# A change to a kernel

A Trainium2 kernel in raw Bass. Each change is traced through the code before it is run; then its result is given, and at the end why.

## The inputs

From the reference program:

~~~python
D_MODEL = 1024
BATCH = 1
SEQ = 256
DEPTH = 2
HEAD_DIM = 64
MIX_WIDTH = D_MODEL
N_HEADS_A = (MIX_WIDTH // 2) // (2 * HEAD_DIM)
DV_A = 2 * HEAD_DIM
N_HEADS_B = (MIX_WIDTH // 2) // HEAD_DIM
DILATED_PATTERNS = ((128, 1), (512, 4), (2048, 16))
N_HEADS_C = (MIX_WIDTH // 2) // HEAD_DIM
MOBA_BLOCK = 256
MOBA_TOPK = 3
MOBA_Q_CHUNK = 16
N_HEADS_D = (MIX_WIDTH // 2) // HEAD_DIM
FORGET_BIAS_INIT = 4.0
Q_BLOCK = 128
NUM_BUCKETS = 32
MAX_DISTANCE = 128
N_BIAS_HEADS = max(N_HEADS_A + N_HEADS_B, N_HEADS_C)
D_FF = -(-8 * D_MODEL // (3 * 256)) * 256
LN_EPS = 1e-5
DEEPNORM_ALPHA = (2 * DEPTH) ** 0.25
DEEPNORM_BETA = (8 * DEPTH) ** -0.25
ATTN_SCALE = HEAD_DIM ** -0.5
AB_SIZES = [N_HEADS_A * 2 * HEAD_DIM, N_HEADS_A * 2 * HEAD_DIM, N_HEADS_A * DV_A,
            N_HEADS_B * HEAD_DIM, N_HEADS_B * HEAD_DIM, N_HEADS_B * HEAD_DIM]
CD_SIZES = [N_HEADS_C * HEAD_DIM] * 3 + [N_HEADS_D * HEAD_DIM] * 3 + [N_HEADS_D]
IN_AB = sum(AB_SIZES)
NA_KH = 8
def setup_inputs(seed=0):
    out = dict(first_inputs(seed))
    for name, value in second_inputs(seed + 1).items():
        if name != "x":
            out[name + "_2"] = value
    return out
def setup_inputs(seed=0):
    import zlib
    import numpy as np
    out = dict(_drawn_inputs(seed))
    spreads = {}
    factors = {'b_ada': 3.955,
     'diff_subln_g': 8.0,
     'forget_b': 32.056,
     'b_ada_2': 2.797,
     'norm_g_2': 8.0,
     'qk_norm_g_2': 8.0,
     'na_rpb_2': 8.0,
     'wa_sink_2': 8.0}
    for name, (base, spread) in spreads.items():
        noise = np.random.default_rng([zlib.crc32(name.encode()), seed]).standard_normal(out[name].shape)
        drawn = base * np.exp(spread * noise) if base else spread * noise
        out[name] = jnp.asarray(drawn.astype(out[name].dtype))
    for name, factor in factors.items():
        out[name] = (out[name] * factor).astype(out[name].dtype)
    return out
~~~

## The kernel

This version passes the check below. Parts that the changes do not touch are left out, as marked.

~~~python
from contextlib import ExitStack
import numpy as np
import concourse.bass as bass
from concourse import mybir
F32 = mybir.dt.float32
F32R = mybir.dt.float32r
ALU = mybir.AluOpType
ACT = mybir.ActivationFunctionType
AX = mybir.AxisListType
P = 128
D = 1024
NT = D // P
T = 256
# ... lines 14 to 16 left out
HD = 64
# ... lines 18 to 24 left out
SCALE = HD ** -0.5
LAMBDA_INIT = 0.8 - 0.6
NA_H = 8
RPB_H, RPB_W = 15, 31
NEG = -1e30
BIAS_L = 384
# ... lines 31 to 34 left out
NA_ROWS, NA_WIDTH = 7, 128
NA_LINE = 2 * NA_H * NA_ROWS * NA_WIDTH
T5_COPIES = 16
def shape_constants():
# ... lines 39 to 42 left out
    half = np.arange(P) // HD
# ... lines 44 to 87 left out
    def __init__(self, sem, credit=0):
        self.sem, self.total, self.credit = sem, credit, credit
    def take(self, n):
        at = self.total
# ... lines 92 to 104 left out
def each(eng, lo, hi, unroll, body, chain=None, links=0):
    for s in range(lo, hi):
        body(At(None, s, 1, 1))
class Chain:
    def __init__(self, eng, sem):
        self.eng, self.sem, self.k, self.reg, self.per = eng, sem, 0, None, 0
# ... lines 111 to 119 left out
    def wait(self, k):
        self.eng.wait_ge(self.sem, self.reg * self.per + k if self.reg is not None else k)
    def link(self, ins):
        self.wait(self.mark(ins))
class Chunk:
    def __init__(self, n, kind, weight, k0, kt, c0, cw, order):
        self.n, self.kind, self.weight = n, kind, weight
# ... lines 127 to 131 left out
class Stage:
    def __init__(self, kind, *, ada=None, bias=None, bias_in=None, chunks=None, diff=None,
                 first=None, gain=None, gain_b=None, gate=None, groups=None, h_wait=None, half=None, hidden=None,
                 hi=None, host=None, items=None, koff=None, ktile=None, last_ln=None, layer=None, hosted=None,
                 mm=None, n=None, name=None, nblk=None, need=None, normed=None, o_wait=None, out=None, pairs=None,
                 q_in=None, qoff=None, qtile=None, ready=None, rmm=None, ro=None, root=None, rows=None, sums=None, scale=None,
                 shift=None, silu=None, sink=None, sq=None, steps=None, take=None, unroll=None, vblk=None,
                 vcol=None, vrow=None, vw=None, what=None, x=None, x_out=None, a32=None, halves=None, sub=None):
        self.kind, self.ada, self.bias, self.bias_in = kind, ada, bias, bias_in
        self.chunks, self.diff, self.first, self.gain, self.gain_b = chunks, diff, first, gain, gain_b
        self.gate, self.groups, self.h_wait, self.half, self.hidden = gate, groups, h_wait, half, hidden
        self.hi, self.host, self.items, self.koff, self.ktile = hi, host, items, koff, ktile
        self.last_ln, self.layer, self.hosted, self.mm, self.n = last_ln, layer, hosted, mm, n
        self.name, self.nblk, self.need, self.normed, self.o_wait, self.out = name, nblk, need, normed, o_wait, out
        self.pairs, self.q_in, self.qoff, self.qtile, self.ready = pairs, q_in, qoff, qtile, ready
        self.rmm, self.ro, self.root, self.rows, self.sums, self.scale = rmm, ro, root, rows, sums, scale
# ... lines 148 to 159 left out
        self.chunks, self.host, self.grp = chunks, host, grp
# ... lines 161 to 174 left out
def _build(nc, ctx, a, c, out):
    def sem(name):
        return ctx.enter_context(nc.semaphore(name))
    def sb(name, shape, dt=F32):
        return ctx.enter_context(nc.sbuf_tensor(name, shape, dt))
    X = sb("X", [P, NT, 2 * T])
# ... lines 181 to 188 left out
    ident = sb("ident", [P, P])
    ones = sb("ones", [P, P])
    head_sum = sb("head_sum", [P, 32])
    rotate = sb("rotate", [P, P])
    SILU_C = sb("silu_c", [P, 24])
    C_COLS = sb("c_cols", [P, 24])
# ... lines 195 to 197 left out
    E_COLS = sb("head_gain_cols", [P, 9])
# ... lines 199 to 202 left out
    SINK = sb("sink", [P, 16])
# ... lines 204 to 207 left out
    NSINK = sb("neg_sink", [P, 16])
    MX = sb("min_part", [P, 4])
    NM = sb("neg_max", [P, 4])
# ... lines 211 to 216 left out
    def region(name, shape, dt=F32, at=None):
        size = 4 * int(np.prod(shape[1:]))
        if at is None:
            at = used["at"]
            used["at"] = at + (size + 31) // 32 * 32
        return nc.alloc_sbuf_tensor_at(name, shape, dt, offset=at)
    AH = region("hidden_hi", [P, NF, 2 * T], F32R)
    AL = region("hidden_lo", [P, NF, 2 * T], F32R)
    used["at"] = base
    QB = region("q", [P, 8, 2 * T])
    KB = region("k", [P, 8, 2 * T])
    VB = region("v", [P, 4 * 640])
    PR = region("probs", [P, 4, 512])
    PT = region("probs_turned", [P, 4, 4, P])
    BT = region("bias", [P, 4096])
    o_at = used["at"]
    OF = region("o_diff", [P, 4, T])
    COS = region("cos", [P, T], at=o_at)
    SIN = region("sin", [P, T], at=o_at + 4 * T)
    dup = [region(f"dup{k}", [P, P], at=o_at + 8 * T + 4 * P * k) for k in range(2)]
    CAUSAL = region("causal", [P, T])
    NEIGH = region("neighbour", [P, T])
    WINDOW = region("window", [P, 2, T])
# ... lines 240 to 246 stand in the diff
    T5MASK = region("t5_mask", [N_T5, BIAS_L])
    T5ROW = region("t5_rows", [N_T5, BIAS_L])
    RPB = region("rpb_rows", [NA_H, 2, NA_ROWS, NA_WIDTH])
    LROW = region("lambda_rows", [P, 4, HD])
    LPROD = region("lambda_prod", [P, 2, HD])
    FRAW = region("forget_raw", [P, KC, 8])
    assert used["at"] <= nc.sbuf_usable_end
    OUTR = XIN
# ... lines 255 to 264 left out
    BANK = [ctx.enter_context(nc.psum_tensor(f"bank{b}", [P, 512], F32)) for b in range(8)]
    PAIR = [(BANK[0], BANK[1]), (BANK[2], BANK[3])]
    B_T, B_STAT, B_ADA = (BANK[4], BANK[5]), BANK[6], BANK[7]
    B_O = (BANK[6], BANK[7])
    t5_dram = nc.dram_tensor("t5_skew", (T5_COPIES, N_T5, BIAS_L), F32, kind="Internal").ap()
    na_lines = nc.dram_tensor("na_lines", (2 * NA_H, NA_ROWS * NA_WIDTH), F32, kind="Internal").ap()
    na_dram = nc.dram_tensor("na_skew", (64, NA_LINE), F32, kind="Internal").ap()
    landed = [sem(f"chunk_landed{i}") for i in range(RAW)]
    hi_done = sem("hi_done")
    lo_done = (sem("lo_done_even"), sem("lo_done_odd"))
    piece_used = Tally(sem("piece_used"), SPLIT)
    ada_used, ada_sum, ada_out = sem("ada_used"), sem("ada_sum"), sem("ada_out")
# ... lines 277 to 283 stand in the diff
    lam_sum, lam_exp = sem("lambda_sums"), sem("lambda_exp")
    h_ready = Tally(sem("h_ready"), 2)
    mod_src, mod_hi, mod_t2 = Tally(sem("mod_src")), Tally(sem("mod_hi")), Tally(sem("mod_t2"), 2)
# ... lines 287 to 307 left out
    credited = [piece_used, ev_act, ev_dve, h_ready, mod_t2, act32, stat_mm, act_ready,
                 exp_done, copied, o_done, qn_read]
    CHUNKS, PIECES, GROUPS, ADA = [], [], [], []
    W = {"ada": [a["w_ada"][0], a["w_ada"][1], a["w_ada_2"][0], a["w_ada_2"][1]]}
# ... lines 312 to 314 left out
    def chunk(kind, w, k0, kt, c0, cw=CW, order=None):
        ch = Chunk(len(CHUNKS), kind, w, k0, kt, c0, cw, order)
# ... lines 317 to 334 left out
        m, at = ch.order
# ... lines 336 to 338 left out
        ch = chunk("a", view(W["ada"][m]), AK * (k % AG), AK, AW * (k // AG), AW, order=(m, k // AG))
# ... lines 340 to 346 left out
    ROUNDS = ((8, 9, 12), (10, 11, 4, 5), (6, 7, 0, 1), (2, 3))
# ... lines 348 to 363 left out
        kind = it.what[0]
# ... lines 365 to 373 left out
    def need(ada, last):
        n = sum(ADA_CHUNKS[:ada]) + D // CW * (last + 1)
        assert n <= len(ADA), (n, len(ADA))
        return n // AG
    def mod(kind, ada, shift, scale, n, gain=None, gain_b=None, last_ln=False):
        s = add(kind, ada=ada, shift=shift, scale=scale, n=n, gain=gain, gain_b=gain_b, last_ln=last_ln,
                need=None if last_ln else need(ada, max(shift, scale)))
        if kind != "mod":
# ... lines 382 to 388 left out
        if not last_ln:
            s.src = mod_src.take(8) if kind != "mod" else None
            s.hi, s.t2, s.h = (t.take(8) for t in (mod_hi, mod_t2, h_ready))
    def ffn(w_in, w_out, n, ada, gate, half, hosted, first):
        steps, host = [], hosted
        for s in range(NF // 2):
            g = chunk("g", view(w_in), 0, KC, CW * s)
            a1 = ada_chunk() if host and len(ADA) < sum(ADA_CHUNKS) else None
            u = chunk("g", view(w_in), 0, KC, DFF + CW * s)
            steps.append(Step(g=g, u=u, host=a1, gg=group("act"), ug=group("dve")))
        done = len(ADA) if steps[-1].host is None and host else None
# ... lines 400 to 402 left out
        for m in range(4):
            cs = [chunk("g", view(w_out), k, min(KC, NF - k), CW * m) for k in range(0, NF, KC)]
            groups.append(Rows(chunks=cs, host=ada_chunk() if steps[-1].host and m < 3 else None,
                               grp=group("dve")))
        add("proj", n=n, groups=groups, ada=ada, gate=gate, half=half, hidden=True, first=first,
            ready=act_ready.total, x_out=x_ready.take(1),
            need=need(ada, gate))
    def w_out(w, n, ada, gate, first, hosted):
        groups = [Rows(chunks=[chunk("g", view(w), 0, KC, CW * m)], host=ada_chunk() if m < hosted else None,
                       grp=group("dve")) for m in range(4)]
        all_hosted = len(ADA) if ada == 3 else None
        add("proj", hosted=all_hosted, n=n, groups=groups, ada=ada, gate=gate, half=False, hidden=False, first=first,
            ready=o_done.total, x_out=x_ready.take(1),
            need=need(ada, gate))
    def qkv(w, items, n, hosted, q_n, layer):
        st = add("qkv", n=n, items=[], ready=h_ready.total, first=n == T, layer=layer)
        for c0, what in items:
# ... lines 420 to 426 left out
        st.done = ev_act.total
        if layer >= 2:
            st.sq, st.sums, st.root, st.rstd = qn_sq.take(13), qn_sums.take(13), qn_root.take(4), qn_rstd.take(4)
            st.rows = {t: q_n if t < 8 else n for t in range(13)}
# ... lines 431 to 436 left out
        st.hosted = len(ADA)
        state.update(q_in=st.done, normed=None, hosted=st.hosted)
    def heads(qtile, ktile, vcol, out, bias, sink=None, diff=False, nblk=lambda qt: 4, qoff=0, koff=0, vblk=0,
              vrow=640, vw=P):
        return [Half(n=0, p=p, qt=qt, nb=nblk(qt), q=qtile(p), k=ktile(p), qoff=qoff, koff=koff, vblk=vblk,
                     vcol=vcol(p), vw=vw, vrow=vrow, bias=bias and (lambda hh, p=p, qt=qt: bias(p, hh, qt)),
                     sink=None if sink is None else sink(p), diff=diff, out=out(p))
                for p in range(4) for qt in range(2)]
    def attention(halves, sub=None):
        s = add("attn", halves=halves, sub=sub, **state)
        s.bias_in = bias_in.total
        for n, h in enumerate(halves):
# ... lines 449 to 451 left out
            h.sk = sink_done.take(2) if h.sink is not None else None
# ... lines 453 to 456 left out
        for n, h in enumerate(halves):
# ... lines 458 to 460 left out
        at = 0
# ... lines 462 to 464 left out
    def causal_heads(q, k, vcol, out_tile, bias, diff=False):
        return heads(lambda p: q + p, lambda p: k + p, lambda p: vcol + P * p, lambda p: out_tile + p, bias,
                     diff=diff, nblk=lambda qt: qt + 1, vrow=D)
# ... lines 468 to 472 left out
    add("setup")
    ada_run(8)
    mod("mod", 0, 0, 1, T)
# ... lines 476 to 482 stand in the diff
    w_out(a["w_o"][0], T, 0, 2, True, 4)
    mod("ln", 0, 3, 4, T, gain=0, gain_b=32)
    ffn(a["w_ffn_in"][0], a["w_ffn_out"][0], T, 0, 5, False, True, True)
    mod("ln", 1, 0, 1, T, gain=8, gain_b=40)
# ... lines 487 to 493 stand in the diff
    FORGET = PLAN[-1].halves[8:]
    w_out(a["w_o"][1], T, 1, 2, True, 3)
    mod("ln", 1, 3, 4, T, gain=16, gain_b=48)
    ffn(a["w_ffn_in"][1], a["w_ffn_out"][1], T, 1, 5, False, True, True)
    mod("ln", 1, 0, 0, T, gain=24, gain_b=56, last_ln=True)
    for l in range(DEPTH):
        last = l == DEPTH - 1
        n = 2 * T
        mod("rms", 2 + l, 0, 1, n, gain=64 + 24 * l)
        ffn(a["w_ffn_up_2"][l, 0], a["w_ffn_down_2"][l, 0], n, 2 + l, 2, True, True, False)
        mod("rms", 2 + l, 3, 4, n, gain=64 + 24 * l + 8)
# ... lines 505 to 521 left out
        mod("rms", 2 + l, 6, 7, n2, gain=64 + 24 * l + 16)
        ffn(a["w_ffn_up_2"][l, 1], a["w_ffn_down_2"][l, 1], n2, 2 + l, 8, True, True, False)
    add("finish")
    assert len(ADA) == sum(ADA_CHUNKS), len(ADA)
# ... lines 526 to 533 left out
        ch = p.chunk
# ... lines 535 to 547 left out
    def wait_slot(eng, at, f):
        if f(at.u).n < RAW:
            return
        before = lambda s: CHUNKS[f(s).n - RAW]
        if before(at.u).kind == "g":
            wait_split(eng, at, lambda s: before(s).pieces[-2])
            if at.reg is not None:
                eng.sem_inc(sp_waited, 1)
# ... lines 556 to 558 left out
        if at.reg is not None:
            eng.sem_inc(sp_waited, 1)
# ... lines 561 to 563 left out
    def wait_apart(eng, on, value, count):
        eng.wait_ge(on, value)
        eng.sem_inc(count, 1)
    block = ctx.enter_context(nc.Block())
    @block.sync
    def _(sp):
        def load(at, f):
            ch = f(at.u)
            wait_slot(sp, at, f)
            src = ch.weight[:, ch.k0:ch.k0 + ch.kt, bass.ds(at(lambda s: f(s).c0), ch.cw)]
            sp.dma_start(raw_ap(ch.n, ch.kt, ch.cw), src).then_inc(landed[ch.n % RAW], 16)
# ... lines 575 to 586 left out
        def bias(s, part, parts):
# ... lines 588 to 593 left out
            if s.what == "t5":
                h0, n = s.rows
                tiles = [(CAUSAL[:, :], c["neg_causal"])]
                for r in range(0, P, T5_COPIES):
                    src = bass.AP(t5_dram.tensor, h0 * BIAS_L + P - 1 - r,
                                  [[N_T5 * BIAS_L - 1, T5_COPIES], [BIAS_L, n], [1, T]])
                    tiles.append((BT[r:r + T5_COPIES, 0:n * T].rearrange("p (h k) -> p h k", h=n), src))
            else:
                tiles, row = [], NA_ROWS * NA_WIDTH
                for q in range(4):
                    half, qt = q % 2, q // 2
                    for h in range(NA_H):
                        src = bass.AP(na_dram.tensor, (s.layer * NA_H + h) * row + (3 - q) * NA_WIDTH + 63,
                                      [[NA_LINE - 1, 64], [NA_WIDTH, 4], [1, 64]])
                        dst = BT[64 * half:64 * half + 64, 512 * h + T * qt:512 * h + T * qt + T]
                        tiles.append((dst.rearrange("p (i k) -> p i k", i=4), src))
                if part == 0:
                    for dst, src in ((SPREAD, c["head_spread"]), (COS[:, :], c["cos"]), (SIN[:, :], c["sin"]),
                                     (dup[0][:, :], c["dup0"]), (dup[1][:, :], c["dup1"])):
                        sp.dma_start(dst, src).then_inc(spread_in, 16)
                tiles += [(NEIGH[:, :], c["neg_neighbour"]), (WINDOW[:, :, :].rearrange("p q k -> p (q k)"), c["neg_window"])]
            for dst, src in tiles[len(tiles) * part // parts:len(tiles) * (part + 1) // parts]:
                sp.dma_start(dst, src).then_inc(bias_in.sem, 16)
        for s, after in zip(PLAN, PLAN[1:] + [None]):
# ... lines 618 to 641 left out
    def _(pool):
        chain = Chain(pool, pool_chain)
        def const(dst, src):
            pool.dma_start(dst, src).then_inc(const_in, 16)
        def setup():
            for t in credited:
                pool.sem_inc(t.sem, t.credit)
# ... lines 649 to 663 left out
            for l in range(2):
                src = RPB[:, l, :, :].rearrange("h i w -> h (i w)")
                pool.dma_start(na_lines[l * NA_H:(l + 1) * NA_H, :], src).then_inc(skew_out, 16)
            pool.dma_start(FRAW[:, :, :], view(a["w_in_cd"][0])[:, :, 3 * D:3 * D + 8]).then_inc(fg_in, 16)
# ... lines 668 to 689 left out
        for s in PLAN:
            if s.kind == "setup":
                setup()
            elif s.kind in ("mod", "ln", "rms") and not s.last_ln:
# ... lines 694 to 698 left out
                    pool.dma_start(sel, c["neg_select"].rearrange("h (a p) -> h a p", a=8)).then_inc(fg_sel, 16)
                pool.wait_ge(fg_cum, 2)
                pool.dma_start(CUMS[1], CUMS[0]).then_inc(fg_sel, 16)
# ... lines 702 to 707 stand in the diff
    def _(pe):
        closed, one = {"at": 0}, At(None, 0, 1, 1)
        def mm(o, w, x, start, stop):
# ... lines 711 to 715 left out
        def ada(at, f):
# ... lines 717 to 721 left out
        def sum_rows(g):
            nv = vectors(ADA[AG * g])
# ... lines 724 to 726 left out
            for j in range(AW // P):
                for v in range(nv):
                    ins = mm(B_ADA[:, j * nv + v:j * nv + v + 1],
                             ACC[:, g % 2, v, j * P:(j + 1) * P], ones[:, 0:1], True, True)
# ... lines 731 to 736 left out
        def features(at, f, grp, kt_all, k_base, xh, xl, n, width=2, left=None, ready=None, hook=None):
            ch = f(at.u)
            for i, pc in enumerate(ch.pieces):
# ... lines 740 to 766 left out
        def modulated(last):
            return lambda kk: pe.wait_ge(h_ready.sem, last - NT + kk + 1)
        def qk_norm(s, i, j):
            for what in QK_AT.get((i, j), ()):
# ... lines 771 to 779 left out
                elif kind in ("spread", "rope", "dup"):
                    pe.wait_ge(qn_read.sem, s.take[what] - 1)
                    o = B_T[s.take[what] % 2]
                    if kind == "spread":
# ... lines 784 to 786 left out
                        rows = slice(32 * k, 32 * k + 32)
# ... lines 788 to 795 left out
        def qkv(s):
            for i, it in enumerate(s.items):
# ... lines 798 to 817 left out
                if it.host:
                    ada(one, lambda _: it.host)
            if s.hosted:
                close(s.hosted)
        def ffn_in(s):
            def step(at, ready=None):
                wait_bank(at, lambda k: s.steps[k].gg)
                features(at, lambda k: s.steps[k].g, s.steps[at.u].gg, KC, 0, HH, HL, s.n, ready=ready)
                if s.steps[at.u].host:
                    ada(at, lambda k: s.steps[k].host)
# ... lines 828 to 833 left out
        def proj(s, norm):
            xh, xl, kt = (AH, AL, NF) if s.hidden else (HH, HL, NT)
# ... lines 836 to 840 left out
            def two(at):
                for b in range(2):
                    grp = lambda k: s.groups[2 * k + b]
                    wait_bank(at, lambda k: grp(k).grp)
                    for j in range(len(grp(0).chunks)):
                        features(at, lambda k: grp(k).chunks[j], grp(at.u).grp, kt, KC * j, xh, xl, s.n,
                                 ready=hidden if s.hidden and at.u == 0 and b == 0 else None)
                    if grp(at.u).host:
                        ada(at, lambda k: grp(k).host)
                    if b or at.u:
                        sums(norm, 2 * at.u + b - 1, s.groups[2 * at.u + b - 1].grp.done)
            for k in range(2):
                two(At(None, k, 1, 1))
# ... lines 854 to 860 stand in the diff
                ins = pe.transpose(BANK[0][:, at:at + n], r[:, :], ident[0:n, 0:n])
                at += n
# ... lines 863 to 878 stand in the diff
                    if done:
                        pe.wait_ge(ev_dve.sem, done)
                    ins = mm(B_STAT[:, 0:s.n], ones[:, :], X[:, t, 0:s.n], t == 0, t == NT - 1)
                    if t == NT - 1:
# ... lines 883 to 885 left out
        def squares(s, t, bank):
            pe.wait_ge(stat_in.sem, s.stat_in + t + 1)
            mm(bank[:, 0:s.n], ones[:, :], T1[:, t % 2, 0:s.n], t == 0, t == NT - 1).then_inc(stat_mm.sem, 1)
        def busy(n):
            for _ in range(n):
                mm(B_T[1][:, 0:P], ident[:, :], ones[:, :], True, True)
        def stats(s, before):
# ... lines 893 to 895 left out
                sums(s, m)
            if s.kind == "ln":
                busy(4)
# ... lines 899 to 904 stand in the diff
                nk, at = P * h.nb, h.qoff + P * h.qt
                forget = h in FORGET
                if h is FORGET[0]:
# ... lines 908 to 910 left out
                o = [BANK[2 * (h.n % 2) + hh] for hh in range(2)]
                for hh in range(2):
                    half = slice(HD * hh, HD * hh + HD)
                    ins = mm(o[hh][:, 0:nk], QB[half, h.q, at:at + P], KB[half, h.k, h.koff:h.koff + nk], True,
# ... lines 915 to 927 left out
            def turn(h):
                for k in range(h.slots):
# ... lines 930 to 932 left out
                    for hh in range(h.units) if h.slots == 1 else (k,):
                        pe.wait_ge(probs.sem, h.pb + hh + 1)
                        for b in range(h.nb):
                            ins = pe.transpose(bank[:, col:col + P], PR[:, 2 * (h.n % 2) + hh, P * b:P * b + P],
                                               ident[:, :])
# ... lines 938 to 953 left out
            def sub_sums():
                for j in range(2):
                    pe.wait_ge(sub_sq, j + 1)
                    pe.wait_ge(copied.sem, s.sub_cp + j - 1)
                    mm(B_T[(s.sub_cp + j) % 2][:, :], ones[:, :], T1[:, j, :], True, True).then_inc(sub_mm, 1)
            pe.wait_ge(ev_act.sem, s.q_in)
# ... lines 960 to 981 left out
        for before, s, after in zip([None] + PLAN, PLAN, PLAN[1:] + [None]):
            if s.kind == "setup":
                setup()
            elif s.kind == "ada":
                for ch in s.chunks:
                    ada(one, lambda _, ch=ch: ch)
# ... lines 988 to 1001 left out
    def _(act):
        chain = Chain(act, act_chain)
        late = list(range(SPLIT))
        one = At(None, 0, 1, 1)
        def split(at, f):
# ... lines 1007 to 1010 left out
            act.activation(WH[:, p.g % SPLIT, 0:p.kt * CW].rearrange("p (t n) -> p t n", n=CW),
                           raw_ap(ch.n, ch.kt, CW)[:, p.k0:p.k0 + p.kt, :], ACT.Copy).then_inc(hi_done, 1)
        def flush():
            while late:
                g = late.pop(0)
                split(one, lambda _: PIECES[g])
        def used(at, f):
            act.wait_ge(piece_used.sem, at(lambda s: f(s).g + SPLIT + 1))
# ... lines 1019 to 1030 stand in the diff
            rows(ROWS[3][32:64, :], a["ln_b"].rearrange("l j (t p) -> (l j t) p", p=P))
            rows(ROWS[3][64:112, :], a["norm_g_2"].rearrange("l j (t p) -> (l j t) p", p=P))
# ... lines 1033 to 1055 stand in the diff
        def squares(s, m, done):
            if s.kind == "rms":
                act.wait_ge(ev_dve.sem, done)
                for t in (2 * m, 2 * m + 1):
                    square(s, t)
        def stats(s, before):
            act.wait_ge(x_ready.sem, s.x)
            for t in range(6 if s.kind == "rms" and before.kind == "proj" else 0, NT):
# ... lines 1064 to 1066 left out
            act.wait_ge(stat_mm.sem, s.stat + NT)
            bank, eps = (B_T[0], EPS[:, 0:1]) if s.kind == "ln" else (B_STAT, EPS[:, 1:2])
            act.activation(RB[:, 0:s.n], bank[:, 0:s.n], ACT.Sqrt, bias=eps, scale=1.0 / D).then_inc(rstd_sq.sem, 1)
        def modulate(s):
            act.wait_ge(ada_out, s.need)
            ad = AD[s.ada]
            def tile(at):
                par, t = at.u % 2, at(lambda k: k)
                if s.kind != "mod":
                    act.wait_ge(mod_src.sem, at(lambda k: s.src + k + 1))
                wait_apart(act, h_ready.sem, at(lambda k: s.h + k - 1), act_waited)
                for v in range(s.n // T):
                    cols = slice(v * T, v * T + T)
                    src = T1[:, par, cols] if s.kind == "rms" else \
                        X[:, bass.ds(t, 1), cols].rearrange("p o n -> p (o n)")
                    sc = GS[:, bass.ds(t, 1), v] if s.kind == "rms" else ad[:, bass.ds(at(lambda k: 8 * s.scale + k), 1), v]
                    sh = ad[:, bass.ds(at(lambda k: 8 * s.shift + k), 1), v]
                    ins = act.activation(T2[:, par, cols], src, ACT.Identity, bias=sh, scale=sc)
                ins.then_inc(mod_t2.sem, 1)
            each(act, 0, 8, 2, tile)
        def qk_squares(s, it):
            pair = PAIR[it.grp.n % 2]
            for j, t in enumerate(item_tiles(it)):
                (r, k), w = place(t), s.rows[t]
# ... lines 1091 to 1093 left out
        def qk_roots(s, i, j):
            for kind, r in QK_AT.get((i, j), ()):
                if kind == "sums":
                    rows = slice(0, 32 * len(ROUNDS[r]))
# ... lines 1098 to 1102 left out
        def qkv(s):
            if s.layer == 0:
                act.wait_ge(skew_out, 48)
            for i, it in enumerate(s.items):
# ... lines 1107 to 1115 left out
                if kind in "qk":
                    dst, t = (QB if kind == "q" else KB), it.what[1]
# ... lines 1118 to 1133 left out
                ins.then_inc(ev_act.sem, 1)
        def ffn_in(s):
            n = s.n
            def hidden_hi(at):
                t = at(lambda k: 2 * k)
                wait_apart(act, act32.sem, at(lambda k: s.a32 + k + 1), act_waited)
                act.activation(AH[:, bass.ds(t, 2), 0:n], T2[:, :, 0:n], ACT.Copy).then_inc(act_hi.sem, 1)
            def step(at):
# ... lines 1142 to 1147 left out
                act.activation(T1[:, 1, 0:n], PAIR[gg.n % 2][1][:, 0:n], ACT.Silu).then_inc(silu_g.sem, 1)
                act.wait_ge(silu_g.sem, at(lambda k: s.silu + k + 1))
                act.sem_inc(ev_act.sem, 1)
# ... lines 1151 to 1168 left out
        def attn(s):
# ... lines 1170 to 1186 left out
            def copy(h):
                for k in range(h.slots):
# ... lines 1189 to 1195 left out
                    act.activation(PT[:, slot % 4, 0:nb, :], bank[:, 0:P * nb].rearrange("p (b n) -> p b n", n=P),
                                   ACT.Copy).then_inc(copied.sem, 1)
# ... lines 1198 to 1202 left out
            def sub_roots():
# ... lines 1204 to 1209 left out
                act.sem_inc(sub_rt, 1)
            exp(hs[0])
            for i, h in enumerate(hs):
# ... lines 1213 to 1219 left out
        for before, s, after in zip([None] + PLAN, PLAN, PLAN[1:] + [None]):
            if s.kind == "setup":
                setup()
            elif s.kind == "ada":
                flush()
            elif s.kind in ("mod", "ln", "rms"):
                if s.kind != "mod":
# ... lines 1227 to 1232 stand in the diff
                ffn_in(s)
            elif s.kind == "proj":
                proj(s, after)
            elif s.kind == "attn":
                attn(s)
            elif s.kind == "finish":
                for b in (0, 2):
                    act.wait_ge(out_mm, b + 1)
                    act.activation(OUTR[:, b // 2, 0:512], BANK[b][:, :], ACT.Copy).then_inc(out_cp, 1)
    @block.vector
    def _(dve):
        chain = Chain(dve, dve_chain)
# ... lines 1245 to 1249 left out
        def flush():
            while late:
                g = late.pop(0)
                split(one, lambda _: PIECES[g])
        def used(at, f):
            dve.wait_ge(piece_used.sem, at(lambda s: f(s).g + SPLIT + 1))
        def ada(at, f, part=0, parts=1):
# ... lines 1257 to 1265 left out
            for k in range(AK * part // parts, AK * (part + 1) // parts):
                for v in range(nv):
                    acc = ACC[:, g % 2, v, :]
                    i = first + k if ch.order[0] < 2 else 8 + 2 * (first + k) + v
                    if first + k == 0:
                        ins = dve.tensor_scalar(acc, w[:, k, :], SILU_C[:, i:i + 1], None, ALU.mult)
                    else:
                        chain.wait(closed["acc"][v])
                        ins = dve.scalar_tensor_tensor(out=acc, in0=w[:, k, :], scalar=SILU_C[:, i:i + 1], in1=acc,
                                                       op0=ALU.mult, op1=ALU.add)
                    closed["acc"][v] = chain.mark(ins)
            if part == parts - 1:
                chain.wait(closed["acc"][nv - 1])
                dve.sem_inc(ada_used, 1)
        def ahead_of(at, f, host=None, hook=None):
            n = len(f(at.u).pieces)
            for i in range(n):
                ahead(at, lambda k: f(k).pieces[i], split, late)
                if host:
                    ada(at, host, i, n)
# ... lines 1286 to 1291 left out
        def columns(g):
            m, at = ADA[AG * g].order
            nv, n = vectors(ADA[AG * g]), AW // P
# ... lines 1295 to 1297 left out
            if nv == 2:
                b = b[:, :, None].broadcast_to([P, n, 2])
                o, i = AD[m][:, n * at:n * at + n, :], B_ADA[:, 0:2 * n].rearrange("p (c v) -> p c v", v=2)
            else:
                o, i = AD[m][:, n * at:n * at + n, 0], B_ADA[:, 0:n]
            dve.tensor_tensor(o, i, b, ALU.add).then_inc(ada_out, 1)
        def setup():
            dve.memset(ZERO[:, :], 0.0)
# ... lines 1306 to 1332 stand in the diff
            chain.link(dve.tensor_tensor(LPROD[:, :, :], pairs[:, :, 0, :], pairs[:, :, 1, :], ALU.mult))
            dve.tensor_reduce(LAM[:, 0:2], LPROD[:, :, :], AX.X, ALU.add).then_inc(lam_sum, 1)
            dve.wait_ge(lam_exp, 1)
            ins = dve.scalar_tensor_tensor(out=LAM[:, 4:5], in0=LAM[:, 3:4], scalar=LAMBDA_INIT, in1=LAM[:, 2:3],
                                           op0=ALU.subtract, op1=ALU.subtract)
            chain.link(ins)
            dve.wait_ge(fg_hi, 1)
# ... lines 1340 to 1346 stand in the diff
            n, ad = s.n, AD[s.ada]
            rms = s.kind == "rms"
            if rms:
                nv = n // T
                g = G_COLS[:, s.gain:s.gain + 8][:, :, None].broadcast_to([P, 8, nv])
                chain.link(dve.tensor_tensor(GS[:, :, 0:nv], ad[:, 8 * s.scale:8 * s.scale + 8, 0:nv], g, ALU.mult))
            if s.kind == "ln":
                dve.wait_ge(mean_mm.sem, s.mean + 1)
                for t in range(NT):
                    dve.scalar_tensor_tensor(out=X[:, t, 0:n], in0=B_STAT[:, 0:n], scalar=-1.0 / D, in1=X[:, t, 0:n],
                                             op0=ALU.mult, op1=ALU.add).then_inc(centred.sem, 1)
                dve.wait_ge(centred.sem, s.cen + NT)
            if s.kind != "mod":
                dve.wait_ge(rstd_sq.sem, s.rstd + 1)
                chain.link(dve.reciprocal(RB[:, 0:n], RB[:, 0:n]))
            linked = s.kind == "ln"
            def tile(at):
                par, t = at.u % 2, at(lambda k: k)
                x = flat(X[:, bass.ds(t, 1), 0:n])
                if s.kind != "mod":
                    if not s.last_ln:
                        dve.wait_ge(mod_t2.sem, at(lambda k: s.t2 + k - 1))
                    ins = dve.tensor_tensor(T1[:, par, 0:n], x, RB[:, 0:n], ALU.mult)
                    if rms:
                        ins.then_inc(mod_src.sem, 1)
                    else:
                        chain.link(ins)
                        ins = dve.tensor_scalar(x, T1[:, par, 0:n],
                                                G_COLS[:, bass.ds(at(lambda k: s.gain + k), 1)],
                                                G_COLS[:, bass.ds(at(lambda k: s.gain_b + k), 1)], ALU.mult, ALU.add)
                        if s.last_ln:
                            return
                        ins.then_inc(mod_src.sem, 1)
                    dve.wait_ge(mod_src.sem, at(lambda k: s.src + k + 1))
                for v in range(n // T):
                    cols = slice(v * T, v * T + T)
                    src = T1[:, par, cols] if rms else flat(X[:, bass.ds(t, 1), cols])
# ... lines 1384 to 1390 left out
        def ffn_in(s):
            n = s.n
            def step(at):
# ... lines 1394 to 1403 left out
                dve.sem_inc(ev_dve.sem, 1)
# ... lines 1405 to 1407 left out
        def proj(s):
            n, ad = s.n, AD[s.ada]
            dve.wait_ge(ada_out, s.need)
            for m, g in enumerate(s.groups):
# ... lines 1412 to 1434 left out
                dve.sem_inc(g.grp.tally.sem, 1)
            dve.sem_inc(x_ready.sem, 1)
# ... lines 1437 to 1448 left out
        def forget_cum():
# ... lines 1450 to 1455 left out
            chain.link(dve.drain())
# ... lines 1457 to 1460 left out
            dve.tensor_scalar(NCUM[0], CUM[0], -1.0, None, ALU.mult).then_inc(fg_cum, 1)
        def qk_norm(s, i, j):
            for what in QK_AT.get((i, j), ()):
                kind, t = what
                if kind == "recip":
                    rows = slice(0, 32 * len(ROUNDS[t]))
                    dve.wait_ge(qn_root.sem, s.root + t + 1)
                    dve.reciprocal(RB[rows, :], RB[rows, :]).then_inc(qn_rstd.sem, 1)
# ... lines 1469 to 1490 left out
        def attn(s):
            dve.wait_ge(bias_in.sem, s.bias_in)
            hs = s.halves
            def maxima(h):
# ... lines 1495 to 1497 left out
                for hh in range(2) if free else ():
                    j = first + hh
                    dve.wait_ge(scores.sem, h.u + hh + 1)
                    o, src = (MX if h.bias else NM)[:, j:j + 1], BANK[j][:, free]
# ... lines 1502 to 1511 left out
                for hh in range(2) if h.bias else ():
                    j, w = first + hh, min(nk, T)
                    if free:
                        chain.wait(marks[hh])
# ... lines 1516 to 1520 left out
            def row_scale(h):
# ... lines 1522 to 1532 left out
                else:
                    for hh in range(2):
                        p0 = PR[:, first + hh, 0:nk]
                        dve.tensor_scalar(p0, p0, RI[:, first + hh:first + hh + 1], None, ALU.mult
                                          ).then_inc(probs.sem, 1)
            def join(h):
                first, nk = 2 * (h.n % 2), P * h.nb
                dve.wait_ge(second.sem, h.second + 1)
                dve.scalar_tensor_tensor(out=PR[:, first, 0:nk], in0=PR[:, first, 0:nk], scalar=RI[:, first:first + 1],
                                         in1=PR[:, first + 1, 0:nk], op0=ALU.mult, op1=ALU.add).then_inc(probs.sem, 1)
            def take(h, pair):
# ... lines 1544 to 1547 left out
                else:
                    hi, lo = HH[:, h.out, h.qoff:h.qoff + T], HL[:, h.out, h.qoff:h.qoff + T]
                    chain.link(dve.tensor_copy(hi, o))
# ... lines 1551 to 1553 left out
            for i, h in enumerate(hs):
# ... lines 1555 to 1563 left out
            take(hs[-1], (len(hs) - 1) // 2)
        for s in PLAN:
            if s.kind == "setup":
                setup()
# ... lines 1568 to 1581 stand in the diff
                        forget_cum()
                        continue
                    ahead_of(one, lambda _: it.chunk, (lambda _: it.host) if it.host else None,
# ... lines 1585 to 1593 left out
            elif s.kind == "finish":
                for b in (1, 3):
                    dve.wait_ge(out_mm, b + 1)
                    dve.tensor_copy(OUTR[:, b // 2, 512:1024], BANK[b][:, :]).then_inc(out_cp, 1)
_INS = ["x", "c", "rel_bias", "w_ada", "b_ada", "ln_g", "ln_b", "w_in_ab", "diff_lambda", "diff_subln_g",
        "w_in_cd", "forget_b", "w_o", "w_ffn_in", "w_ffn_out", "c_2", "ctx_2", "c_ctx_2", "w_ada_2", "b_ada_2",
        "norm_g_2", "w_ffn_up_2", "w_ffn_down_2", "w_in_2", "w_out_2", "qk_norm_g_2", "na_rpb_2", "wa_sink_2"]
def kernel(**inputs):
# ... lines 1602 to 1613 left out
    out = nc.dram_tensor("out_0_dram", (1, T, D), F32, kind="ExternalOutput").ap()
# ... lines 1615 to 1617 left out
~~~

## The check

Each version is built for the chip and then run in the instruction-level simulator with its race detector on. The run must end, and the outputs must be finite and agree with the reference within bounds. A version can fail by a data race, a semaphore race, a deadlock, NaN or inf, wrong values, a read of memory that it has not written, or a refusal by the build. The simulator fills memory that was never written with NaN and refuses most reads of bytes that still belong to an earlier tile.

## Change 1, to the kernel above

~~~diff
--- before.py
+++ after.py
@@ -240,7 +240,6 @@
     assert used["at"] <= nc.sbuf_usable_end and base + 2 * NF * 2 * T * 4 <= nc.sbuf_usable_end
     used["at"] = base
     XIN = region("x_rows", [P, 2, D])
-    CIN = region("ctx_rows", [P, 2, D])
     ROWS = [region(f"rows{k}", [n, P]) for k, n in enumerate((120, 72, 72, 112, 9))]
     ONEHOT = region("onehot", [32, BIAS_L])
     TABLE = region("table", [32, N_T5])
@@ -277,7 +276,8 @@
     ev_act, ev_dve = Tally(sem("evac_act"), 2), Tally(sem("evac_dve"), 2)
     const_in, rows_in, setup_mm = sem("const_in"), sem("rows_in"), sem("setup_mm")
     tokens_in = sem("tokens_in")
-    TURN_BANKS = (3, 4, 5, 6, 1, 0, 3, 4)
+    cond_in, ctx_in, ctx_mm, ctx_done = sem("cond_in"), sem("ctx_in"), sem("ctx_turned"), sem("ctx_done")
+    TURN_BANKS = (3, 4, 5, 6)
     setup_act, t5_rows, region_free = sem("x_turned"), sem("t5_rows_ready"), sem("lambda_done")
     skew_out, skew_src, na_out = sem("skew_out"), sem("skew_src"), sem("na_out")
     silu_done, cols_done = sem("silu_done"), sem("cols_done")
@@ -476,7 +476,7 @@
     qkv(a["w_in_ab"][0],
         [(0, ("q", 0)), (256, ("q", 2)), (512, ("k", 0)), (768, ("k", 2)), (1024, ("v", 0)), (1280, ("v", 256)),
          (1536, ("q", 4)), (1792, ("q", 6)), (2048, ("k", 4)), (2304, ("k", 6)), (2560, ("v", 512)),
-         (2816, ("v", 768))], T, 10, T, 0)
+         (2816, ("v", 768))], T, 8, T, 0)
     add("bias", what="t5", rows=(0, 12), take=bias_in.take(16 * 9))
     attention(causal_heads(0, 0, 0, 0, t5(lambda p, hh: p), diff=True)
               + causal_heads(4, 4, 512, 4, t5(lambda p, hh: 4 + 2 * p + hh)), sub=(10, 11, 12))
@@ -487,7 +487,7 @@
     qkv(a["w_in_cd"][0],
         [(0, ("q", 0)), (256, ("q", 2)), (3072, ("forget",)), (512, ("k", 0)), (768, ("k", 2)), (1024, ("v", 0)),
          (1280, ("v", 256)), (1536, ("q", 4)), (1792, ("q", 6)), (2048, ("k", 4)), (2304, ("k", 6)),
-         (2560, ("v", 512)), (2816, ("v", 768))], T, 8, T, 1)
+         (2560, ("v", 512)), (2816, ("v", 768))], T, 10, T, 1)
     add("bias", what="t5", rows=(12, 8), take=bias_in.take(16 * 9))
     attention(causal_heads(0, 0, 0, 0, t5(lambda p, hh: 2 * p + hh))
               + causal_heads(4, 4, 512, 4, lambda p, hh, qt: CAUSAL[:, T - P * (qt + 1):T]))
@@ -702,6 +702,11 @@
             elif s.kind == "attn":
                 if s.sub:
                     pool.wait_ge(skew_out, 48)
+                    pool.wait_ge(ev_act.sem, s.q_in)
+                    for q in range(2):
+                        pool.dma_start(X[:, 4 * q:4 * q + 4, T:2 * T],
+                                       a["ctx_2"][0, P * q:P * q + P, :].rearrange("p (t n) -> p t n", t=4)
+                                       ).then_inc(ctx_in, 16)
                     pool.dma_start(na_dram, na_lines.rearrange("h w -> (h w)").rearrange("(o n) -> o n", o=1)
                                    .broadcast_to([64, NA_LINE])).then_inc(na_out, 16)
     @block.tensor
@@ -854,7 +859,9 @@
             if s.hosted:
                 close(s.hosted)
         def setup():
-            pe.wait_ge(rows_in, 16 * 14)
+            pe.wait_ge(cond_in, 16 * 4)
+            pe.transpose(B_ADA[:, 0:24], ROWS[0][0:24, :], ident[0:24, 0:24]).then_inc(setup_mm, 1)
+            pe.wait_ge(rows_in, 16 * 10)
             at = 0
             for r in ROWS:
                 n = r.shape[0]
@@ -863,16 +870,20 @@
             ins.then_inc(setup_mm, 1)
             pe.wait_ge(const_in, 16 * 9)
             mm(BANK[2][0:N_T5, 0:BIAS_L], TABLE[:, :], ONEHOT[:, :], True, True).then_inc(setup_mm, 1)
-            pe.wait_ge(tokens_in, 32)
-            for i, b in enumerate(TURN_BANKS):
-                src, k = (XIN, CIN)[i // 4], i % 4
-                if i >= 4:
-                    pe.wait_ge(setup_act, i - 3)
+            pe.wait_ge(tokens_in, 16)
+            for k, b in enumerate(TURN_BANKS):
                 for t in range(2):
                     for q in range(2):
                         ins = pe.transpose(BANK[b][:, T * t + P * q:T * t + P * q + P],
-                                           src[:, q, P * (2 * k + t):P * (2 * k + t + 1)], ident[:, :])
+                                           XIN[:, q, P * (2 * k + t):P * (2 * k + t + 1)], ident[:, :])
                 ins.then_inc(setup_mm, 1)
+        def context():
+            pe.wait_ge(ctx_in, 32)
+            for f in range(NT):
+                for q in range(2):
+                    ins = pe.transpose(BANK[f // 2][:, T * (f % 2) + P * q:T * (f % 2) + P * q + P],
+                                       X[:, 4 * q + f // 2, T + P * (f % 2):T + P * (f % 2) + P], ident[:, :])
+            ins.then_inc(ctx_mm, 1)
         def sums(s, m, done=None):
             for t in (2 * m, 2 * m + 1):
                 if s.kind == "ln":
@@ -899,6 +910,8 @@
                 for t in range(NT):
                     squares(s, t, B_T[0])
                     busy(1)
+            if s.last_ln:
+                context()
             busy(22 if s.kind == "rms" else 12)
         def attn(s):
             def score(h):
@@ -1019,12 +1032,19 @@
         def rows(dst, src):
             act.dma_start(dst, src).then_inc(rows_in, 16)
         def setup():
-            rows(ROWS[0][0:8, :], a["c"].rearrange("a (t p) -> (a t) p", p=P))
-            rows(ROWS[0][8:16, :], a["c_2"].rearrange("a (t p) -> (a t) p", p=P))
-            rows(ROWS[0][16:24, :], a["c_ctx_2"].rearrange("(t p) -> t p", p=P))
+            cond = [(ROWS[0][0:8, :], a["c"].rearrange("a (t p) -> (a t) p", p=P)),
+                    (ROWS[0][8:16, :], a["c_2"].rearrange("a (t p) -> (a t) p", p=P)),
+                    (ROWS[0][16:24, :], a["c_ctx_2"].rearrange("(t p) -> t p", p=P)), (ident[:, :], c["ident"])]
+            for dst, src in cond:
+                act.dma_start(dst, src).then_inc(cond_in, 16)
+            rows(ones[:, :], c["ones"])
             rows(ROWS[0][24:120, :], a["b_ada"].rearrange("l (t p) -> (l t) p", p=P))
-            rows(ident[:, :], c["ident"])
-            rows(ones[:, :], c["ones"])
+            act.wait_ge(cols_done, 1)
+            act.activation(SILU_C[:, 0:8], C_COLS[:, 0:8], ACT.Silu)
+            pairs = SILU_C[:, 8:24].rearrange("p (t v) -> p t v", v=2)
+            for v in range(2):
+                ins = act.activation(pairs[:, :, v], C_COLS[:, 8 + 8 * v:16 + 8 * v], ACT.Silu)
+            ins.then_inc(silu_done, 1)
             for l in range(2):
                 rows(ROWS[1 + l][:, :], a["b_ada_2"][l].rearrange("(t p) -> t p", p=P))
             rows(ROWS[3][0:32, :], a["ln_g"].rearrange("l j (t p) -> (l j t) p", p=P))
@@ -1033,23 +1053,21 @@
             rows(ROWS[4][0:1, :], a["diff_subln_g"])
             for hf in range(2):
                 rows(ROWS[4][1:9, hf * HD:(hf + 1) * HD], a["qk_norm_g_2"].rearrange("l j d -> (l j) d"))
-            for dst, src in ((XIN, a["x"]), (CIN, a["ctx_2"])):
-                act.dma_start(dst[:, :, :], src.rearrange("a (q p) d -> p (a q) d", p=P)).then_inc(tokens_in, 16)
-            act.wait_ge(cols_done, 1)
-            act.activation(SILU_C[:, 0:8], C_COLS[:, 0:8], ACT.Silu)
-            pairs = SILU_C[:, 8:24].rearrange("p (t v) -> p t v", v=2)
-            for v in range(2):
-                ins = act.activation(pairs[:, :, v], C_COLS[:, 8 + 8 * v:16 + 8 * v], ACT.Silu)
-            ins.then_inc(silu_done, 1)
-            for i, b in enumerate(TURN_BANKS):
-                act.wait_ge(setup_mm, 3 + i)
-                half = (i // 4) * T
-                act.activation(X[:, 2 * (i % 4):2 * (i % 4) + 2, half:half + T],
-                               BANK[b][:, :].rearrange("p (t n) -> p t n", t=2), ACT.Copy).then_inc(setup_act, 1)
+            act.dma_start(XIN[:, :, :], a["x"].rearrange("a (q p) d -> p (a q) d", p=P)).then_inc(tokens_in, 16)
+            for k, b in enumerate(TURN_BANKS):
+                act.wait_ge(setup_mm, 4 + k)
+                act.activation(X[:, 2 * k:2 * k + 2, 0:T], BANK[b][:, :].rearrange("p (t n) -> p t n", t=2),
+                               ACT.Copy).then_inc(setup_act, 1)
+        def lambdas():
             act.wait_ge(lam_sum, 1)
             act.activation(LAM[:, 2:4], LAM[:, 0:2], ACT.Exp).then_inc(lam_exp, 1)
             act.wait_ge(fg_in, 16)
             act.activation(FH[:, :, :], FRAW[:, :, :], ACT.Copy).then_inc(fg_hi, 1)
+        def context():
+            act.wait_ge(ctx_mm, 1)
+            for b in range(4):
+                act.activation(X[:, 2 * b:2 * b + 2, T:2 * T], BANK[b][:, :].rearrange("p (t n) -> p t n", t=2),
+                               ACT.Copy)
         def square(s, t):
             act.wait_ge(stat_mm.sem, s.stat + t - 1)
             act.activation(T1[:, t % 2, 0:s.n], X[:, t, 0:s.n], ACT.Square).then_inc(stat_in.sem, 1)
@@ -1227,6 +1245,10 @@
                     stats(s, before)
                 if not s.last_ln:
                     modulate(s)
+                else:
+                    context()
+                if s.kind == "mod":
+                    lambdas()
             elif s.kind == "qkv":
                 qkv(s)
             elif s.kind == "ffn_in":
@@ -1306,27 +1328,26 @@
             dve.memset(EPS[:, 0:1], LN_EPS)
             dve.memset(EPS[:, 1:2], NORM_EPS)
             dve.wait_ge(setup_mm, 1)
-            at = 0
+            dve.tensor_copy(C_COLS[:, :], B_ADA[:, 0:24]).then_inc(cols_done, 1)
+            dve.wait_ge(silu_done, 1)
+        def parameters():
+            dve.wait_ge(setup_mm, 2)
             b0 = BANK[0]
-            dve.tensor_copy(C_COLS[:, :], b0[:, 0:24])
             dve.tensor_copy(B1[:, :, :], b0[:, 24:120].rearrange("p (l n) -> p l n", l=2))
             dve.tensor_copy(B2[:, :, :], b0[:, 120:264].rearrange("p (l n) -> p l n", l=2))
             dve.tensor_copy(G_COLS[:, :], b0[:, 264:376])
             chain.link(dve.tensor_copy(E_COLS[:, :], b0[:, 376:385]))
-            dve.sem_inc(cols_done, 1)
             for j in (1, 2, 4, 5):
                 dve.tensor_scalar(B1[:, :, 8 * j:8 * j + 8], B1[:, :, 8 * j:8 * j + 8], 1.0, None, ALU.add)
             for j in (1, 4, 7):
                 dve.tensor_scalar(B2[:, :, 8 * j:8 * j + 8], B2[:, :, 8 * j:8 * j + 8], 1.0, None, ALU.add)
             dve.tensor_scalar(E_COLS[:, 0:1], E_COLS[:, 0:1], 1.0 - LAMBDA_INIT, None, ALU.mult)
             for k in (1, 3, 5, 7):
-                ins = dve.tensor_scalar(E_COLS[:, k:k + 1], E_COLS[:, k:k + 1], -SCALE, None, ALU.mult)
+                dve.tensor_scalar(E_COLS[:, k:k + 1], E_COLS[:, k:k + 1], -SCALE, None, ALU.mult)
             dve.wait_ge(const_in, 16 * 9)
-            ins = dve.tensor_scalar(NSINK[:, :], SINK[:, :], -1.0, None, ALU.mult)
-            chain.link(ins)
-            dve.wait_ge(silu_done, 1)
+            chain.link(dve.tensor_scalar(NSINK[:, :], SINK[:, :], -1.0, None, ALU.mult))
         def lambdas():
-            dve.wait_ge(setup_mm, 2)
+            dve.wait_ge(setup_mm, 3)
             dve.scalar_tensor_tensor(out=T5ROW[:, :], in0=BANK[2][0:N_T5, 0:BIAS_L], scalar=-1.0, in1=T5MASK[:, :],
                                      op0=ALU.mult, op1=ALU.add).then_inc(t5_rows, 1)
             pairs = LROW[:, :, :].rearrange("p (a b) d -> p a b d", b=2)
@@ -1340,7 +1361,6 @@
             dve.tensor_tensor(FL[:, :, :], FRAW[:, :, :], FH[:, :, :].bitcast(F32), ALU.subtract).then_inc(fg_lo, 1)
             dve.wait_ge(fg_lo, 1)
             dve.sem_inc(region_free, 1)
-            dve.wait_ge(setup_act, 8)
         def flat(ap):
             return ap.rearrange("p o n -> p (o n)")
         def norm(s):
@@ -1568,14 +1588,17 @@
             elif s.kind == "ada":
                 for ch in s.chunks:
                     ada(one, lambda _, ch=ch: ch)
-                    if ch is s.chunks[3]:
-                        lambdas()
+                    if ch is s.chunks[1]:
+                        parameters()
+                flush()
                 close(s.hosted)
-                flush()
+                dve.wait_ge(setup_act, 4)
             elif s.kind in ("mod", "ln", "rms"):
                 if s.need:
                     dve.wait_ge(ada_out, s.need)
                 norm(s)
+                if s.kind == "mod":
+                    lambdas()
             elif s.kind == "qkv":
                 for i, it in enumerate(s.items):
                     if it.what[0] == "forget":
~~~

### Trace

1. The hunks, in order.
 - Region list: `CIN` goes, so `ROWS` onward moves down 8192 bytes.
 - Semaphores: `cond_in, ctx_in, ctx_mm, ctx_done` are new, and `TURN_BANKS` shrinks to (3, 4, 5, 6).
 - Hosted ada chunks: first `qkv` 10 to 8, second 8 to 10.
 - Pool, attention with `sub`: two DMAs of `ctx_2` into the upper half of `X`.
 - PE setup: early transpose into `B_ADA`; waits become 64 on `cond_in`, 160 on `rows_in`, 16 on `tokens_in`. PE `context()` runs after the last ln.
 - ACT setup: reordered; `lambdas` moves behind `mod`, and `context()` behind the last ln.
 - DVE setup: split into `setup` and `parameters`; `flush` now precedes `close`, and the wait on `setup_act` is 4.

2. Setup counts. `cond` holds four DMAs, so 64. `rows` is called for ones, b_ada, two b_ada_2, ln_g, ln_b, norm_g_2, diff_subln_g and two qk halves: ten, so 160. `setup_mm` runs 1 (cond), 2 (rows), 3 (table), 4 to 7 (turns). ACT waits `4 + k`, DVE waits 1, 2, 3. All agree.

3. Is `B_ADA[:, 0:24]` overwritten before DVE copies it? DVE copies it in `setup`, ahead of its first `ada`, whose `ada_used` increment comes later. PE sums need the `ACC` that DVE makes after that copy. `silu_done` sits on the last of three ACT writes, ahead of any DVE read of `SILU_C`. Closed.

4. `CIN` removal only lowers addresses. `XIN` takes 0 to 8192 and `ROWS` starts at 8192 from base, all inside the aliased q/k area. ACT still waits `skew_out, 48` before it writes `QB` for layer 0, and PE reads of `XIN` precede the `setup_act` chain. The other waiters on `region_free` are left out.

5. Context layout. DMA q puts token p of half q, feature 256t+n, at `X[p, 4q+t, T+n]`. For f=0 PE reads tile 4q, columns T to T+127: features 0 to 127. For f=5 it reads tile 4q+2, columns T+128 on: features 640 to 767, into bank 2 columns 256+128q. For f=7, bank 3. ACT copies bank b to tiles 2b and 2b+1. Values are right, and `ctx_mm` is raised by the last transpose, so every read of raw context precedes the overwrite. The Trainium skill states that matmuls complete in program order.

6. Does anything use the upper half of `X` between? Stages before the depth loop have n=T and touch `0:n`. Banks 0 to 3 at `context()`: PE has passed `squares`, which follow `stat_in`, which for ln follow `centred` from DVE, after its evacuations. Closed.

7. ACT reads in `mod` the `X` that it wrote in setup. DVE's wait on `setup_act` now stands after `close`. Does `ada_out` still carry the order? DVE `flush` precedes `close`; the low split uses the high part that ACT makes in its own later `flush`, behind the copies, though the split's wait is left out. This appears covered. The Rms squares after ACT's `context()` are a similar same-engine read; the loop body at 1064 to 1066 is left out.

8. DVE `lambdas` now reads `BANK[2]` after `norm` of the mod stage, while the second qkv item writes `PAIR[1]`, banks 2 and 3. `wait_bank` need not hold it. Order rests on where `t5_rows` is awaited (Pool lines left out) or on when the item's low piece is split. Possible, not shown.

9. Hosted counts. `need` shows `n = sum(ADA_CHUNKS[:ada]) + D // CW * (last + 1)`, with D//CW = 4. `ada_run(8)` gives 8 chunks; need(0,1) = 8, met through the explicit `close`. First qkv: old total 18, new 16. `w_out(..., 4)`: old 22, new 20. `mod("ln", 0, 3, 4)` needs 4·5 = 20: old spare 2, new spare 0. The build's `assert n <= len(ADA)` holds at 20 <= 20.

10. Later points. The ffn has 11 steps (NF = 22) and three hosted rows: old 36, new 34. need(1,1) = 24+8 = 32, spare 2 instead of 4. Second qkv: 34+9 = 43, as before, and `w_out(...,3)` gives 46 against 44. So the first ln has no spare, and these later points have 2 each.

11. Does a group finish when its last chunk is hosted, or only later? The code calls `close(s.hosted)` after the ada stage, after qkv, and in PE's `proj` only `if s.hosted`, where `all_hosted = len(ADA) if ada == 3 else None`. The state `closed = {"at": 0}` and these calls point to chunks being summed behind the stream, the tail needing a close. In the ada==3 projection there is a close. The bodies at 717 to 721, 1257 to 1265 and 1286 to 1291 are left out.

12. Following it: the first `w_out` has ada=0, so `hosted=None` and no close. Chunk 19 is hosted with row m=3, the last one. If summing lags by even one chunk, its group waits for chunk 20, hosted in the first `ffn_in`. Before that, DVE runs `dve.wait_ge(ada_out, s.need)` for the ln, with need 20 // AG, and ACT's `modulate` waits for the same value. `ada_out` is raised only by DVE's own `columns`, which would stand behind that wait on the same queue. DVE would wait for itself, PE for `stat_in`, and the run would stop. In the old version chunks 20 and 21 drove the sum before the ln.

13. Weighing: layouts, counts and the context path close. The bank 2 read in step 8 is possible only. The missing close at the first ln is met on every schedule if summing lags, as the conditional `close` indicates. The forecast is a hang at the first ln, with the hidden ada bodies as the remaining doubt.

Verdict before the run: it deadlocks (chance of passing: 35 in 100).

### Result

The version deadlocked.

~~~text
DeadlockException: Deadlock detected!
simulate(): machine quiescent with 40 timeline(s) still parked — deadlock:
  Core 0: DVE waits for an instruction of its own.
  Core 0: DVE is stuck at I-24418 (EventSemaphore, just before kernel.py:1376): ada_out (Sem110) is 9 and must be >= 10. DVE I-24517 (TensorTensor, kernel.py:1325) would add 1, but comes 56 instructions after this wait, on the same engine; 50 more instructions would add to i
~~~

## Trying a fix

Step 12 names it: `ada_out` 9 against 10 is need 20 over two chunks, and DVE's increment comes 56 instructions later. The hosted counts return to 10 and 8, restoring two spare chunks and total 47. Step 7's ACT read after `context()` also gets the unused `ctx_done`.

~~~diff
--- before.py
+++ after.py
@@ -477,5 +477,5 @@
         [(0, ("q", 0)), (256, ("q", 2)), (512, ("k", 0)), (768, ("k", 2)), (1024, ("v", 0)), (1280, ("v", 256)),
          (1536, ("q", 4)), (1792, ("q", 6)), (2048, ("k", 4)), (2304, ("k", 6)), (2560, ("v", 512)),
-         (2816, ("v", 768))], T, 8, T, 0)
+         (2816, ("v", 768))], T, 10, T, 0)
     add("bias", what="t5", rows=(0, 12), take=bias_in.take(16 * 9))
     attention(causal_heads(0, 0, 0, 0, t5(lambda p, hh: p), diff=True)
@@ -488,5 +488,5 @@
         [(0, ("q", 0)), (256, ("q", 2)), (3072, ("forget",)), (512, ("k", 0)), (768, ("k", 2)), (1024, ("v", 0)),
          (1280, ("v", 256)), (1536, ("q", 4)), (1792, ("q", 6)), (2048, ("k", 4)), (2304, ("k", 6)),
-         (2560, ("v", 512)), (2816, ("v", 768))], T, 10, T, 1)
+         (2560, ("v", 512)), (2816, ("v", 768))], T, 8, T, 1)
     add("bias", what="t5", rows=(12, 8), take=bias_in.take(16 * 9))
     attention(causal_heads(0, 0, 0, 0, t5(lambda p, hh: 2 * p + hh))
@@ -1068,5 +1068,6 @@
             for b in range(4):
                 act.activation(X[:, 2 * b:2 * b + 2, T:2 * T], BANK[b][:, :].rearrange("p (t n) -> p t n", t=2),
-                               ACT.Copy)
+                               ACT.Copy).then_inc(ctx_done, 1)
+            act.wait_ge(ctx_done, 4)
         def square(s, t):
             act.wait_ge(stat_mm.sem, s.stat + t - 1)
~~~

After the first `w_out`, 8 + 10 + 4 = 22 chunks are taken against a need of 20, as in the passing kernel, so chunks 20 and 21 drive the tenth sum before the wait. Four context copies raise `ctx_done` to 4, so ACT's wait ends and its squares follow the writes. The remaining risk is a later fault that the deadlock hid, in the context path or the depth loop. A pass is likelier. Chance of passing: 77 in 100.

The patched version passed the check.

The pass confirms that two chunks beyond the need of 20 let the first ln go on; no chip ran it. The patch cures the hang but gives up the 8 and 10 split, which a `close` at the first `w_out` could keep, though DVE's part of it lies in left-out lines. "Restoring ... total 47" is wrong: step 10 counts 46, in the failing version as well. The `ctx_done` hunk, which leans on left-out lines, was not tested alone.

## Why change 1 failed

An engine cannot pass its own wait when the increment that the wait needs stands behind it in the same queue. The rule comes from the code and the message. Before the change, two chunks hosted beyond the ln's need pushed the last needed group out, so the first `w_out` needed no close. A chip would hang too, since the Trainium skill calls VectorE's queue strict FIFO.

The trace in hindsight. Step 12 decided it, on step 9's count; both hold. Steps 11 and 12 rested on left-out `ada` bodies, reading the lag from the conditional `close`, and the failing run settles that the lag exists. Step 8's bank 2 doubt concerns lines that the patched version keeps, and that version passed with the race detector on, so no race was reported there; the lines that would give the order are left out. Step 7's remark on the rms squares is a likely second fault that no run showed: `square`, as printed, waits only on `stat_mm`, and the failing version declares `ctx_done` without using it. The patched version orders that read, so whether the race was real stays open.

To carry over. When a change moves pipelined work between hosts, recount the produced total at each wait, and where the work beyond the need does not cover the pipeline's lag, check that something before the wait flushes the last group.
